# A change to a kernel

A Trainium2 kernel in raw Bass. Each change is traced through the code before it is run; then its result is given, and at the end why.

## The inputs

From the reference program:

~~~python
D_MODEL = 1024
BATCH = 1
SEQ = 512
DEPTH = 2
GLA_HEADS = 4
GLA_DK = 64
GLA_DV = 128
GLA_GATE_RANK = 16
GLA_TAU = 16.0
GLA_CHUNK = 64
MLSTM_HEADS = 4
MLSTM_DH = 128
MLSTM_CONV = 4
MLSTM_CHUNK = 64
SB_HEADS = 8
SB_DH = 64
SB_BLOCK = 128
DIL_PAIRS = ((128, 1), (512, 4), (2048, 16))
DIL_HEADS_PER_GROUP = 4
DIL_DH = 64
DIL_HEADS = len(DIL_PAIRS) * DIL_HEADS_PER_GROUP
N_REL_BUCKETS = 32
REL_MAX_DIST = 2048
D_FF = ((8 * D_MODEL + 3 * 256 - 1) // (3 * 256)) * 256
LN_EPS = 1e-5
RES_ALPHA = (2 * DEPTH) ** 0.25
OUT_BETA = (8 * DEPTH) ** -0.25
ADA_SCALE = 0.1
NEG_INF = -1e30
N_EVEN = (DEPTH + 1) // 2
N_ODD = DEPTH // 2
GLA_QK = GLA_HEADS * GLA_DK
GLA_V = GLA_HEADS * GLA_DV
ML_W = MLSTM_HEADS * MLSTM_DH
AB_SPLITS = (GLA_QK, GLA_QK, GLA_V, GLA_V, GLA_GATE_RANK, 2 * ML_W, ML_W, MLSTM_HEADS, MLSTM_HEADS, ML_W)
AB_IN = sum(AB_SPLITS)
AB_OUT = GLA_V + ML_W
SB_W = SB_HEADS * SB_DH
DIL_W = DIL_HEADS * DIL_DH
CD_IN = sum(CD_SPLITS)
def setup_inputs(seed: int = 0) -> dict:
    key = jax.random.key(seed)
    ks = jax.random.split(key, 22)
    nrm = lambda k, shape, s: jax.random.normal(k, shape, jnp.float32) * s
    d = D_MODEL
    return {
        'x': nrm(ks[0], (BATCH, SEQ, d), 1.0),
        'c': nrm(ks[1], (BATCH, d), 1.0),
        'ada_w': nrm(ks[2], (DEPTH, d, 6 * d), ADA_SCALE * d ** -0.5),
        'ada_b': nrm(ks[3], (DEPTH, 6 * d), 0.01),
        'ln_g': 1.0 + nrm(ks[4], (DEPTH, 2, d), 0.02),
        'ln_b': nrm(ks[5], (DEPTH, 2, d), 0.02),
        'ab_w_in': nrm(ks[6], (N_EVEN, d, AB_IN), d ** -0.5),
        'gla_wa_up': nrm(ks[7], (N_EVEN, GLA_GATE_RANK, GLA_QK), GLA_GATE_RANK ** -0.5),
        'gla_ba': nrm(ks[8], (N_EVEN, GLA_QK), 0.1),
        'gla_norm_g': 1.0 + nrm(ks[9], (N_EVEN, GLA_V), 0.02),
        'ml_conv_w': nrm(ks[10], (N_EVEN, MLSTM_CONV, 2 * ML_W), MLSTM_CONV ** -0.5),
        'ml_conv_b': nrm(ks[11], (N_EVEN, 2 * ML_W), 0.01),
        'ml_b_i': nrm(ks[12], (N_EVEN, MLSTM_HEADS), 0.1),
        'ml_b_f': jnp.linspace(3.0, 6.0, MLSTM_HEADS)[None, :] + nrm(ks[13], (N_EVEN, MLSTM_HEADS), 0.1),
        'ml_norm_g': 1.0 + nrm(ks[14], (N_EVEN, ML_W), 0.02),
        'ab_w_out': nrm(ks[15], (N_EVEN, AB_OUT, d), OUT_BETA * AB_OUT ** -0.5),
        'cd_w_in': nrm(ks[16], (N_ODD, d, CD_IN), d ** -0.5),
        'rel_bias': nrm(ks[17], (N_REL_BUCKETS, DIL_HEADS), 0.5),
        'cd_w_out': nrm(ks[18], (N_ODD, CD_OUT, d), OUT_BETA * CD_OUT ** -0.5),
        'ffn_w1': nrm(ks[19], (DEPTH, d, D_FF), d ** -0.5),
        'ffn_w3': nrm(ks[20], (DEPTH, d, D_FF), d ** -0.5),
        'ffn_w2': nrm(ks[21], (DEPTH, D_FF, d), OUT_BETA * D_FF ** -0.5),
    }
def setup_inputs(seed=0):
    import zlib
    import numpy as np
    out = dict(_drawn_inputs(seed))
    spreads = {}
    factors = {'ada_b': 4.543,
     'gla_wa_up': 3.403,
     'gla_ba': 8.0,
     'gla_norm_g': 141.75,
     'ml_conv_b': 8.0,
     'ml_b_i': 200.0,
     'ml_norm_g': 155.636,
     'rel_bias': 4.95}
    for name, (base, spread) in spreads.items():
        noise = np.random.default_rng([zlib.crc32(name.encode()), seed]).standard_normal(out[name].shape)
        drawn = base * np.exp(spread * noise) if base else spread * noise
        out[name] = jnp.asarray(drawn.astype(out[name].dtype))
    for name, factor in factors.items():
        out[name] = (out[name] * factor).astype(out[name].dtype)
    return out
~~~

## The kernel

This version passes the check below. Parts that the changes do not touch are left out, as marked.

~~~python
from contextlib import ExitStack
import numpy as np
import concourse.bass as bass
from concourse import mybir
ALU = mybir.AluOpType
ACT = mybir.ActivationFunctionType
F32 = mybir.dt.float32
F32R = mybir.dt.float32r
U32 = mybir.dt.uint32
P = 128
D = 1024
S = 512
KC = D // P
TB = S // P
# ... lines 15 to 18 left out
ALPHA = 4 ** 0.25
EPS = 1e-5
TAU = 16.0
NEG = -1e30
SLOT = 1024
RAW = 4
RING = 4
CONV_RING = 6
DIL = ((128, 1), (512, 4), (2048, 16))
RES = 4
# ... lines 29 to 32 left out
def stage_table():
    table, n = {}, 0
    def add(name, count):
        nonlocal n
        table[name] = (n, count)
# ... lines 38 to 48 left out
    for layer in (0, 1):
# ... lines 50 to 58 left out
                add(f"out1{p}", 2)
        add(f"ffn{layer}", 4 * (FC // 2))
        for p in range(4):
# ... lines 62 to 71 stand in the diff
            n += STAGES[name][1]
        elif name[-1] == "0":
            table[wide] = (n, OUT_K[wide])
            n += OUT_K[wide]
    return table, n
SLOTS, N_USED = slot_table()
# ... lines 78 to 95 left out
C_N = 642
M_RESET, M_SEL, M_SAME, M_CAUSAL, M_WAUP = 0, 512, 1024, 1152, 1280
M_N = 1536
# ... lines 99 to 114 left out
V_C = 0
V_ADAB = V_C + KC
V_LNG = V_ADAB + 96
V_LNB = V_LNG + 32
V_BA = V_LNB + 32
# ... lines 120 to 124 left out
V_N = V_BF + 1
# ... lines 126 to 128 left out
def build_program(nc, wstream, astream, xT, vecs, const, const0, wa_up, dsel, rel, ln_rows, out):
    ctx = ExitStack()
    sems = {}
    def sem(name):
        if name not in sems:
            sems[name] = ctx.enter_context(nc.semaphore(name))
        return sems[name]
    place = [16512]
    def at(name, shape, dt=F32, offset=None):
        size = int(np.prod(shape[1:])) * 4
        size = (size + 31) // 32 * 32
        if offset is None:
            offset = place[0]
            place[0] += size
        return nc.alloc_sbuf_tensor_at(name, shape, dt, offset=offset)
    xa = at("xa", [P, KC, TB, P])
    x_in = xa[:].rearrange("q n t c -> q n (t c)")
    hi_at = place[0]
    h_hi = at("h_hi", [P, KC, S], F32R)
    h_lo = at("h_lo", [P, KC, S], F32R)
    raw = at("raw", [P, RAW, SLOT])
    w_hi = at("w_hi", [P, RING, SLOT], F32R)
    w_lo = at("w_lo", [P, RING, SLOT], F32R)
    ada_raw_at = place[0]
    ada_raw = at("ada_raw", [P, 2, SLOT])
    ada_acc = at("ada_acc", [P, SLOT])
    tmp = at("tmp", [P, 2, S])
    cst = at("cst", [P, C_N])
    vec = at("vec", [P, V_N])
    c_act = at("c_act", [P, KC])
    mod = at("mod", [P, 12, KC])
    scl = at("scl", [P, 4, KC])
    bia = at("bia", [P, 4, KC])
# ... lines 162 to 165 left out
    stats2 = at("stats2", [P, 16, 6])
    mv2 = at("mv2", [P, 16, 2])
    cols = at("cols", [P, 6, 16])
# ... lines 169 to 174 stand in the diff
        assert arena + (col + int(np.prod(shape[1:]))) * 4 <= 229344, (name, arena)
        return at(name, shape, dt, offset=arena + 4 * col)
    hid_hi = ar("hid_hi", [P, FC, S], 0, F32R)
    hid_lo = ar("hid_lo", [P, FC, S], FC * S, F32R)
    gate_mixer = ar("gate_mixer", [P, D], 8192)
# ... lines 180 to 186 stand in the diff
    vb = ar("vb", [P, TB, 4, 129], 6144)
    qk = ar("qk", [P, KC, S], 8208)
    q_in = ar("q_in", [P, 2, S], 12304)
# ... lines 190 to 195 left out
    t1, t2, t3, scan_b = (ar(n, [P, 2, S], 1024 * i) for i, n in enumerate(("gate_t1", "gate_t2", "gate_t3", "scan_b")))
    a_low = ar("a_low", [16, S], 18960)
# ... lines 198 to 202 left out
    mcon = ar("mcon", [P, M_N], 23008 - M_N)
# ... lines 204 to 224 left out
    ps = ctx.enter_context(nc.psum_tensor("ps", [P, 8, S], F32))
# ... lines 226 to 229 left out
    H_BASE = {"in": 0, "cat0": 8, "norm0": 16, "norm1": 32, "cat1": 48, "norm2": 54, "norm3": 0}
    full_count = [0]
    out_free = []
    uses = []
    where = {}
    def use(name, free, last_slot=None, own=1):
        i = len(uses)
        full = []
        for b in range(2):
            if b < own or last_slot is None:
                full_count[0] += 1
                full.append(("bank_full", full_count[0]))
            else:
                full.append(("slot_done", last_slot + 1))
# ... lines 244 to 252 stand in the diff
        use(name + "+", free1, last(name))
    def vgroup(name):
# ... lines 255 to 261 stand in the diff
    vgroup("vb")
    group("ra", [("ra_ready", 2)], [("ra_ready", 4)])
# ... lines 264 to 286 left out
    def pair(name):
        return 2 * uses[where[name]][0]
    def wait_full(eng, name, b):
        s, v = uses[where[name]][1][b]
        eng.wait_ge(sem(s), v)
    def wait_pair(eng, name):
        i = where[name]
        if i >= 2:
            for s, v in uses[i - 2][2]:
                eng.wait_ge(sem(s), v)
# ... lines 297 to 299 left out
    def tile_of(n, width=P):
        return slice(n * width, (n + 1) * width)
    eps_col = vec_eps[:]
# ... lines 303 to 306 left out
    AV_BANK = (7, 7, 7, 3)
# ... lines 308 to 310 left out
    v_dst = {
# ... lines 312 to 317 left out
    def v_src(name, tb):
        part, b = (name, tb) if tb < 2 else (name + "+", tb - 2)
        bank = ps[:, pair(part) + b, :]
        if name == "vb":
            return bank.rearrange("q (h d) -> q h d", h=4)
        if name[:2] == "vd":
            return (bank[:, 0:256] if name == "vd1" else bank).rearrange("q (a b d) -> q a b d", b=2, d=64)
        return bank
# ... lines 326 to 330 left out
        h, part = score_step(s)
# ... lines 332 to 358 left out
        return ps[:, 4 * hf + n // 2, 256 * (n % 2):256 * (n % 2) + 256]
    def gate_row(i):
# ... lines 361 to 366 stand in the diff
            return wstream[STAGES[name][0] + i]
        panel_size = len(panel_slots(OUT_K[name])) * P * SLOT
        start = (STAGES[name + "0"][0] + i // 4) * P * SLOT + i % 4 * 256
        return bass.AP(wstream.tensor, start, [[SLOT, P], [panel_size, 4], [1, 256]])
# ... lines 371 to 394 stand in the diff
            source = slot_source(s)
            dst = raw[:, s % RAW, :]
            if len(source.shape) == 3:
                dst = dst.rearrange("q (a x) -> q a x", a=4)
            sp.dma_start(dst, source).then_inc(sem(f"raw_landed{s % RAW}"), 16)
# ... lines 400 to 403 left out
        def gate_in(i):
            sp.wait_ge(sem(f"gate_stored{i}"), 16)
            sp.dma_start(gate_row(i).rearrange("q a b c -> q a (b c)"), bass.AP(row_dram.tensor, (6 + i) * D, [[0, P], [256, 4], [1, 256]])).then_inc(sem("gate_landed"), 16)
        def ln_in(i):
            sp.wait_ge(sem("ln_stored"), 32)
            sp.dma_start(ln_rows2[:], bass.AP(row_dram.tensor, i * D, [[0, P], [3 * D, 2], [1, D]])).then_inc(sem("ln_landed"), 16)
        def load_ada(i):
# ... lines 411 to 426 stand in the diff
        gate_in(0)
        ln_in(0)
        for s in range(s0, s0 + 4):
            load(s)
        with sp.Fori(1, FC // 2) as j:
            for u in range(4):
                sp.wait_ge(sem("w_lo_ready"), 4 * j + (s0 + u - RAW + 1))
                sp.dma_start(raw[:, (s0 + u) % RAW, :], wstream[bass.ds(4 * j + (s0 + u + store_of("ffn0")), 1)].rearrange("s p n -> p (s n)")
                             ).then_inc(sem(f"raw_landed{(s0 + u) % RAW}"), 16)
                sp.wait_ge(sem("ada_step"), 4 * j + (36 + u - 1))
# ... lines 437 to 447 left out
                sp.wait_ge(sem("slot_done"), d0)
# ... lines 449 to 452 left out
        sp.wait_ge(sem("slot_done"), d0 + FC)
# ... lines 454 to 468 left out
                sp.wait_ge(sem("w_lo_ready"), 4 * j + (s1 + u - RAW + 1))
# ... lines 470 to 477 left out
                sp.wait_ge(sem("slot_done"), d1)
                gate_in(3)
                sp.dma_start(rows_gb[:], ln_rows).then_inc(sem("in_rows"), 16)
        for tb in range(TB):
# ... lines 482 to 485 left out
    def _(pool):
# ... lines 487 to 489 left out
                                    ALU.subtract).then_inc(sem("w_lo_ready"), 1)
# ... lines 491 to 497 left out
    def _(act):
# ... lines 499 to 502 left out
                act.wait_ge(sem("slot_done"), s - RING + 1)
            nc.scalar.activation(w_hi[:, slot, :], raw[:, slot, :], ACT.Copy).then_inc(sem("w_hi_ready"), 1)
        def hi_until(n):
            for s in range(done[0], min(n, N_USED)):
                to_hi(s, s % RING, s >= RING)
            done[0] = max(done[0], min(n, N_USED))
        def ahead(name):
            hi_until(SLOTS[name][0] + SLOTS[name][1] + RING - 1)
        def hi_of_chunk(e, n):
            act.wait_ge(sem("h_tmp_ready"), e + 1)
            nc.scalar.activation(h_hi[:, n, :], tmp[:, e % 2, :], ACT.Copy).then_inc(sem("h_hi_ready"), 1)
        def warm_sqrt():
# ... lines 515 to 525 stand in the diff
        def v_blocks(name, dst):
            for tb in (0, 2):
# ... lines 528 to 533 stand in the diff
        nc.scalar.preload_act_table_set("natural_log_exp_and_others")
        act.wait_ge(sem("row_step"), 2)
# ... lines 536 to 543 stand in the diff
            nc.scalar.activation(t1[:, p, :], t1[:, p, :], ACT.Exp).then_inc(step, 1)
        for p in range(2):
            act.wait_ge(step, p + 1)
            nc.scalar.activation(t1[:, p, :], t1[:, p, :], ACT.Ln, bias=1.0).then_inc(step, 1)
        for p in range(2):
            act.wait_ge(prep, 2 * p + 6)
            nc.scalar.activation(t1[:, p, :], scan_b[:, p, :], ACT.Exp, scale=1 / TAU).then_inc(step, 1)
            nc.scalar.activation(dec[:, p, :], scan_b[:, p, CHUNK - 1::CHUNK], ACT.Exp, scale=1 / TAU)
            nc.scalar.activation(t3[:, p, :], scan_b[:, p, :], ACT.Exp, scale=-1 / TAU).then_inc(step, 1)
# ... lines 553 to 562 stand in the diff
            for b in range(2):
                ch = 2 * p + b
                wait_full(act, name, b)
                if ch >= CONV_RING:
                    act.wait_ge(sem("conv_done"), ch - CONV_RING + 1)
# ... lines 568 to 582 stand in the diff
            for i in range(4):
                hi_until(SLOTS[name][0] + i + RING)
                x_chunk((0 if name == "ra" else 4) + i)
            ahead(name)
            for tb in range(TB):
                part, b = (name, tb) if tb < 2 else (name + "+", tb - 2)
                wait_full(act, part, b)
                nc.scalar.activation(og[:, tb, col:col + S], ps[:, pair(part) + b, :], func).then_inc(sem(f"{name}_ready"), 1)
# ... lines 591 to 593 left out
        def ml_weights(h):
# ... lines 595 to 599 left out
            for j in range(TB):
                bias = a_col[:, j * 4 + h:j * 4 + h + 1]
# ... lines 602 to 628 left out
            act.wait_ge(sem("h_tmp_ready"), e + 1)
# ... lines 630 to 656 left out
        def ffn(layer):
            s0 = SLOTS[f"ffn{layer}"][0]
            f0 = uses[where[f"gate{layer}_0"]][1][0][1]
            gate = pair(f"gate{layer}_0")
            def step(j, first=False):
# ... lines 662 to 664 left out
                    act.wait_ge(*((sem("bank_full"), 2 * j + f0) if b == 0 else (sem("slot_done"), 4 * j + (s0 + 2))))
                    if first:
                        act.wait_ge(sem("h_ready"), H_BASE[f"norm{2 * layer}"] + 2 * KC)
# ... lines 668 to 683 left out
        def qk_panel(part):
# ... lines 685 to 687 left out
            src = ps[:, pair(part), :]
# ... lines 689 to 694 left out
        for part in ("qc0", "qc1", "kc0", "kc1"):
# ... lines 696 to 718 left out
        for i, part in enumerate(FILL):
# ... lines 720 to 726 left out
                act.wait_ge(sem("ada_step"), 12 * KC)
# ... lines 728 to 740 left out
        def dil_exp(h, kind):
            act.wait_ge(sem("nm_ready"), 1)
            for t in range(TB):
                i = nc.scalar.activation(lgs[kind][:, h, t, :], lgs[kind][:, h, t, :], ACT.Exp,
                                         bias=nm[:, kind, TB * t + h:TB * t + h + 1])
# ... lines 746 to 762 left out
    def _(pe):
        def slot_waits(s):
            pe.wait_ge(sem("w_hi_ready"), s + 1)
            pe.wait_ge(sem("w_lo_ready"), s + 1)
        def mm3(o, w_h, w_l, x_h, x_l, start, stop):
            pe.matmul(o, w_h, x_l, start=start, stop=False)
            pe.matmul(o, w_h, x_h, start=False, stop=False)
            return pe.matmul(o, w_l, x_h, start=False, stop=stop)
        def wpart(w, s, kk, b):
            return w[:, s % RING, kk * 256 + b * P:kk * 256 + (b + 1) * P]
        def turn(i, hf):
            if i == 0 and hf == 0:
                pe.wait_ge(sem("mod_ready"), 5)
# ... lines 776 to 783 left out
        def out_rows(i, name, nk, x_h, x_l, ready, first_wait=None):
# ... lines 785 to 804 left out
                m.then_inc(sem("slot_done"), 1)
# ... lines 806 to 812 left out
                        m.then_inc(sem("slot_done"), 1)
# ... lines 814 to 820 left out
        def halves(i, jobs):
            for hf in range(2):
                part = half_of(hf)
                for q, (name, first) in enumerate(jobs):
                    if hf == 0:
                        wait_pair(pe, name)
                    for u in range(2):
# ... lines 828 to 830 left out
                        for b in range(2):
                            for kk in range(4):
                                k = 4 * u + kk
                                if q == 0 and b == 0:
                                    pe.wait_ge(sem("h_ready"), H_BASE[f"norm{i}"] + KC * hf + k + 1)
                                m = mm3(ps[:, pair(name) + b, part], wpart(w_hi, s, kk, b), wpart(w_lo, s, kk, b),
                                        h_hi[:, k, part], h_lo[:, k, part], k == 0, k == KC - 1)
                                if hf and b == 0 and k == KC - 1:
                                    m.then_inc(sem("bank_full"), 1)
                        if hf:
# ... lines 841 to 853 stand in the diff
                        if ready and b == 0:
                            pe.wait_ge(sem(ready[0]), ready[1] + k + 1)
                        m = mm3(ps[:, bank + b, :], wpart(w_hi, s, kk, b), wpart(w_lo, s, kk, b), x_h[:, k, :], x_l[:, k, :],
                                k == 0, k == nk - 1)
                        if b == 0 and k == nk - 1:
                            m.then_inc(sem("bank_full"), 1)
                m.then_inc(sem("slot_done"), 1)
        def group(name, kk_n, width, beside=None):
            first, count = SLOTS[name]
            wait_pair(pe, name)
            for i in range(count):
                s = first + i
                slot_waits(s)
                for tb in range(TB):
                    part, b = (name, tb) if tb < 2 else (name + "+", tb - 2)
                    if i == 0 and tb == 2:
                        wait_pair(pe, part)
                    o = ps[:, pair(part) + b, 0:width]
                    tokens = slice(tb, S, RES) if name == "vd0" else tile_of(tb)
                    for kk in range(kk_n):
                        k = i * kk_n + kk
                        w = slice(kk * width, (kk + 1) * width)
                        start, stop = k == 0, k == KC - 1
                        pe.matmul(o, h_lo[:, k, tokens], w_hi[:, s % RING, w], start=start, stop=False)
                        pe.matmul(o, h_hi[:, k, tokens], w_hi[:, s % RING, w], start=False, stop=False)
                        m = pe.matmul(o, h_hi[:, k, tokens], w_lo[:, s % RING, w], start=False, stop=stop)
                    if i == count - 1 and tb < TB - 1:
                        m.then_inc(sem("bank_full"), 1)
                m.then_inc(sem("slot_done"), 1)
                if beside is not None:
                    turn_x(beside + i)
        def ada_cols(blk, bank=7):
            pe.wait_ge(sem("ada_step"), KC * (blk + 1) if isinstance(blk, int) else KC * blk + KC)
            for n in range(KC):
                m = pe.matmul(ps[:, bank, n:n + 1], ada_acc[:, tile_of(n)], one_col, start=True, stop=True)
# ... lines 889 to 921 stand in the diff
                m = pe.transpose(ps[:, 6, 16 * k + 4 * tb:16 * k + 4 * tb + 4], rows[:, r, tile_of(tb)], ident[0:4, 0:4])
        m.then_inc(sem("am_full"), 1)
        panel("qkb0", KC, h_hi, h_lo)
        for p in range(2):
            pe.wait_ge(sem("prep_dve"), 2 * p + 14)
# ... lines 927 to 930 left out
        for h in range(4):
            p, e = divmod(h, 2)
            if h == 0:
# ... lines 934 to 941 stand in the diff
            m.then_inc(sem("gla_s_full"), 1)
        panel("qkb2", KC, h_hi, h_lo)
        def chunk_sums(p):
            for c in range(NCH - 1):
                if c == 0:
                    pe.wait_ge(*((sem("gla_p_ready"), 4) if p == 0 else (sem("st_ready"), 7)))
                if c == 0:
                    pe.wait_ge(sem("v_dve"), 2)
# ... lines 950 to 953 left out
                    m.then_inc(sem("kv_full"), 1)
        chunk_sums(0)
# ... lines 956 to 961 stand in the diff
            if tb == 3:
                pe.wait_ge(sem("o_done"), 1)
# ... lines 964 to 988 left out
                pe.wait_ge(sem("qk_ready"), KC)
# ... lines 990 to 998 left out
                pe.wait_ge(sem("v_dve"), 4)
# ... lines 1000 to 1025 left out
                pe.wait_ge(sem("h_tmp_ready"), e - 1)
# ... lines 1027 to 1034 left out
        pe.wait_ge(sem("mod_ready"), 4)
        out_rows(0, "out0", KC, h_hi, h_lo, ("h_ready", H_BASE["cat0"]), ("h_tmp_ready", H_BASE["cat0"] + KC))
        def ffn(layer):
            s0 = SLOTS[f"ffn{layer}"][0]
            i = where[f"gate{layer}_0"]
            def step(j):
# ... lines 1041 to 1053 left out
                                    m.then_inc(sem("bank_full"), 1)
                        m.then_inc(sem("slot_done"), 1)
# ... lines 1056 to 1062 left out
                pe.wait_ge(sem("mod_ready"), 10)
# ... lines 1064 to 1077 left out
        pe.wait_ge(sem("mod_ready"), 11)
# ... lines 1079 to 1108 left out
                pe.wait_ge(sem("mod_ready"), 12)
# ... lines 1110 to 1112 left out
                pe.wait_ge(sem("h_tmp_ready"), H_BASE["cat1"] + 2)
# ... lines 1114 to 1118 left out
        for i, part in enumerate(FILL):
# ... lines 1120 to 1157 left out
        for kind in range(2):
            for t in range(TB):
                src = m_rows[:, t:S:RES] if kind == 0 else m_rows[:, tile_of(t)]
# ... lines 1161 to 1183 left out
        pe.wait_ge(sem("h_tmp_ready"), H_BASE["cat1"] + 4)
# ... lines 1185 to 1191 left out
        pe.wait_ge(sem("h_tmp_ready"), H_BASE["cat1"] + 6)
# ... lines 1193 to 1195 left out
    def _(dve):
        chain = [0]
        V = nc.vector
        def link(ins):
            chain[0] += 1
            ins.then_inc(sem("dve_chain"), 1)
            dve.wait_ge(sem("dve_chain"), chain[0])
        def vcol(c, n=1):
            return vec[:, c:c + n]
        def lo_of_chunk(e, n):
            dve.wait_ge(sem("h_hi_ready"), e + 1)
            V.tensor_tensor(h_lo[:, n, :], tmp[:, e % 2, :], h_hi[:, n, :].bitcast(F32), ALU.subtract).then_inc(sem("h_ready"), 1)
        def tmp_free(e):
            if e >= 2:
                dve.wait_ge(sem("h_ready"), e - 1)
        def ada_slot(i, src, first):
            k = i % KC
            if first:
                if i:
                    dve.wait_ge(sem("ada_step"), i)
                V.tensor_scalar(ada_acc[:], src, c_act[:, k:k + 1], None, ALU.mult).then_inc(sem("ada_step"), 1)
            else:
                dve.wait_ge(sem("ada_step"), i)
                V.scalar_tensor_tensor(ada_acc[:], src, c_act[:, k:k + 1], ada_acc[:], ALU.mult, ALU.add
                                       ).then_inc(sem("ada_step"), 1)
        def mod_block(blk, bank=7):
            dve.wait_ge(sem("ada_cols"), blk + 1)
            V.tensor_tensor(mod[:, blk, :], ps[:, bank, 0:KC], vcol(V_ADAB + blk * KC, KC), ALU.add).then_inc(sem("mod_ready"), 1)
        def ada_block(blk, before=True, ks=range(KC)):
            if blk > 2 and before:
                mod_block(blk - 1)
            for k in ks:
                i = KC * blk + k
                dve.wait_ge(sem(f"ada_landed{i % 2}"), 16 * ((i - 16) // 2 + 1))
                ada_slot(i, ada_raw[:, i % 2, :], k == 0)
        def gate_col(i):
            dve.wait_ge(sem("mod_ready"), (3, 6, 9, 12)[i])
            V.tensor_scalar(gate1[:, i, :], mod[:, (2, 5, 8, 11)[i], :], 1.0, None, ALU.add).then_inc(sem("gate_ready"), 1)
        def derive(i, blk_shift, blk_scale, ln):
            if ln is None:
                V.tensor_scalar(scl[:, i, :], mod[:, blk_scale, :], 1.0, None, ALU.add)
                link(V.tensor_copy(bia[:, i, :], mod[:, blk_shift, :]))
                return
# ... lines 1239 to 1271 stand in the diff
        V.tensor_tensor(rows[:, 1, :], rows[:, 2, :], rows[:, 1, :], ALU.subtract).then_inc(sem("row_step"), 1)
        V.tensor_scalar(rows[:, 0, :], ips, vec[32:36, V_BI:V_BI + 1], None, ALU.add).then_inc(sem("row_step"), 1)
        prep = sem("prep_dve")
        dve.wait_ge(sem("row_act"), 2)
        link(V.tensor_tensor(rows[:, 2, :], rows[:, 2, :], rows[:, 1, :], ALU.subtract))
        link(V.tensor_tensor_scan(rows[:, 1, :], rows[:, 2, :], rows[:, 2, :], 0.0, ALU.add, ALU.min))
        link(V.tensor_tensor(rows[:, 0, :], rows[:, 0, :], rows[:, 1, :], ALU.subtract))
# ... lines 1279 to 1295 stand in the diff
        for p in range(2):
            dve.wait_ge(sem("prep_act"), p + 3)
            V.tensor_tensor(t2[:, p, :], t2[:, p, :], t1[:, p, :], ALU.subtract).then_inc(prep, 1)
            dve.wait_ge(prep, 2 * p + 5)
            V.tensor_tensor_scan(scan_b[:, p, :], mcon[:, M_RESET:M_RESET + S], t2[:, p, :], 0.0, ALU.mult, ALU.add).then_inc(prep, 1)
        for p in range(2):
            dve.wait_ge(prep, 2 * p + 6)
            b3 = scan_b[:, p, :].rearrange("q (c t) -> q c t", t=CHUNK)
            V.tensor_tensor(t2[:, p, :].rearrange("q (c t) -> q c t", t=CHUNK),
# ... lines 1305 to 1320 stand in the diff
        V.tensor_copy(a_col, ps[:, 6, 0:16]).then_inc(sem("am_copied"), 1)
        def conv(p):
            for b in range(2):
                ch = 2 * p + b
                dve.wait_ge(sem("conv_in"), ch + 1)
                if ch >= 2:
                    dve.wait_ge(sem("qk_ready"), ch - 1)
# ... lines 1328 to 1334 left out
                V.scalar_tensor_tensor(y, q_raw[:, ch % CONV_RING, 0:S], tap(0), y, ALU.mult, ALU.add).then_inc(sem("conv_done"), 1)
# ... lines 1336 to 1343 left out
        def states(p):
            for c in range(NCH - 1):
                dve.wait_ge(sem("kv_full"), 2 * p + (1 if c < 4 else 2))
                if c:
                    dve.wait_ge(sem("st_ready"), 7 * p + c)
                for e in range(2):
# ... lines 1350 to 1352 left out
                        i = V.tensor_copy(st[r, p, 0, :], kv)
                    else:
                        i = V.scalar_tensor_tensor(st[r, p, c, :], st[r, p, c - 1, :], dec[r, p, c:c + 1], kv, ALU.mult, ALU.add)
# ... lines 1356 to 1367 stand in the diff
                dve.wait_ge(sem("ra_ready"), TB)
            for h in range(4):
# ... lines 1370 to 1390 left out
                dve.wait_ge(sem("qk_ready"), KC)
# ... lines 1392 to 1446 left out
            V.tensor_scalar(tmp[:, e % 2, :], ps[:, 4 + n % 2, :], vcol(V_GN + n), None, ALU.mult).then_inc(sem("h_tmp_ready"), 1)
# ... lines 1448 to 1453 left out
            dve.wait_ge(sem("h_ready"), max(H_BASE[f"norm{i}"], e - 3))
# ... lines 1455 to 1457 left out
                            ).then_inc(sem("h_tmp_ready"), 1)
# ... lines 1459 to 1462 left out
                            ).then_inc(sem("h_ready"), 1)
# ... lines 1464 to 1471 left out
            dve.wait_ge(sem("mod_ready"), (5, 8, 11)[i])
# ... lines 1473 to 1524 left out
                    dve.wait_ge(*((sem("bank_full"), 2 * j + f0) if b == 0 else (sem("slot_done"), 4 * j + (s0 + 4))))
# ... lines 1526 to 1541 left out
                            dve.wait_ge(sem("ada_step"), 8 * it + (40 + k))
                            V.scalar_tensor_tensor(ada_acc[:], ada_raw[:, k % 2, :], c_act[:, k:k + 1], ada_acc[:], ALU.mult,
                                                   ALU.add).then_inc(sem("ada_step"), 1)
                        else:
                            V.tensor_scalar(ada_acc[:], ada_raw[:, 0, :], c_act[:, 0:1], None, ALU.mult
                                            ).then_inc(sem("ada_step"), 1)
                    step(2 * it + (u + 1))
                dve.wait_ge(sem("ada_cols"), it + 6)
                V.tensor_tensor(mod[:, bass.ds(it + 5, 1), :].rearrange("p o t -> p (o t)"), ps[:, 7, 0:KC],
                                vec[:, bass.ds(KC * it + (V_ADAB + 5 * KC), KC)], ALU.add).then_inc(sem("mod_ready"), 1)
# ... lines 1552 to 1601 left out
            V.tensor_copy(tmp[:, e % 2, :], src).then_inc(sem("h_tmp_ready"), 1)
            lo_of_chunk(e, n)
        softplus(0)
        for i, part in enumerate(FILL):
# ... lines 1606 to 1655 left out
                            ).then_inc(sem("h_tmp_ready" if h % 2 else "dil_out"), 1)
# ... lines 1657 to 1675 left out
    def panel(name, a, nk):
        first = STAGES[name][0]
        for i, (k0, n) in enumerate(panel_slots(nk)):
            s[first + i, :, :n * 256] = tiles(a[k0 * P:(k0 + n) * P], n, 256)
    def group(name, a, kk, width):
        first, count = STAGES[name]
        for i in range(count):
            s[first + i] = tiles(a[i * kk * P:(i + 1) * kk * P], kk, width)
    ab, cd = w["ab_w_in"][0], w["cd_w_in"][0]
    narrow = np.zeros((D, P), np.float32)
# ... lines 1686 to 1697 left out
    for layer, wo, nk in ((0, w["ab_w_out"][0], KC), (1, w["cd_w_out"][0], 6)):
# ... lines 1699 to 1737 left out
    const, const0 = constants()
# ... lines 1739 to 1759 left out
~~~

## The check

Each version is built for the chip and then run in the instruction-level simulator with its race detector on. The run must end, and the outputs must be finite and agree with the reference within bounds. A version can fail by a data race, a semaphore race, a deadlock, NaN or inf, wrong values, a read of memory that it has not written, or a refusal by the build. The simulator fills memory that was never written with NaN and refuses most reads of bytes that still belong to an earlier tile. The race detector takes semaphore waits and drains, with what follows from them, as order. Queue order serves between TensorE's matmuls and transposes, except in the row-tile case below; on another engine it does not order a compute instruction's write after an earlier compute instruction's read, whatever the distance. It also counts as data races, when nothing orders them, two engines on one PSUM bank and 32-partition quadrant, reads included; two matmuls from different row tiles of one tiling mode into one bank and quadrant; and two Pool instructions in which different Q7 cores both read or both write the same 16 partitions, the cores being counted from each operand's start partition. A wait on an engine's compute instruction covers its earlier compute instructions. Most reads of SBUF or PSUM bytes last written under another tensor's name are refused, padding included.

## Change 1, to the kernel above

~~~diff
--- before.py
+++ after.py
@@ -62,10 +62,13 @@
             add(f"down{layer}{p}", len(panel_slots(FC)))
     return table, n
 STAGES, N_SLOTS = stage_table()
+FIRST = (("va", 0), ("qa", 0), ("va", 1), ("va", 2), ("qa", 1), ("va", 3))
 OUT_K = {"out0": KC, "down0": FC, "out1": 6, "down1": FC}
 def slot_table():
-    table, n = {}, 0
+    table, n = {}, len(FIRST)
     for name in STAGES:
+        if name in ("va", "qa"):
+            continue
         wide = name[:-1]
         if wide not in OUT_K:
             table[name] = (n, STAGES[name][1])
@@ -169,6 +172,7 @@
     vec_eps = at("vec_eps", [P, 1])
     nmr = at("nmr", [P, TB])
     warm = at("warm", [P, 1])
+    ones = at("ones", [P, 1])
     arena = place[0]
     assert arena + 22528 * 4 <= 229344, arena
     def ar(name, shape, col, dt=F32):
@@ -180,7 +184,7 @@
     ln_rows2 = ar("ln_rows2", [P, 2, D], 9216)
     gate_ffn = at("gate_ffn", [P, KC, S], offset=hi_at)
     row_dram = nc.dram_tensor("row_scratch", (10, D), F32, kind="Internal").ap()
-    ada_first = ar("ada_first", [P, 16, SLOT], 0)
+    ada_first = ar("ada_first", [P, 4, KC, 2, 256], 0)
     rows_gb = at("rows_gb", [P, 2, D], offset=hi_at + KC * S * 4)
     og = ar("og", [P, TB, D], 0)
     va = ar("va", [P, TB, S], 4096)
@@ -244,9 +248,10 @@
         uses.append((i % 2, full, free))
         where[name] = i
     def last(name):
+        if name == "va":
+            return len(FIRST) - 1
         first, n = SLOTS[name]
         return first + n - 1
-    use("narrow", [("low_ready", 1), ("row_step", 3)], 0)
     V_FREE = {"va": 0, "vb": 1, "vc": 2, "vd0": 3, "vd1": 4}
     def group(name, free0, free1):
         use(name, free0, last(name), own=2)
@@ -255,7 +260,7 @@
         i = V_FREE[name]
         group(name, [("v_act", 2 * i + 1), ("v_dve", 2 * i + 1)], [("v_act", 2 * i + 2), ("v_dve", 2 * i + 2)])
     vgroup("va")
-    use("qa", [("prep_dve", 12)], last("qa"))
+    use("narrow", [("low_ready", 1), ("row_step", 3)], last("narrow"))
     use("ka", [("prep_dve", 16)], last("ka"))
     for p in range(4):
         use(f"qkb{p}", [("conv_in", 2 * p + 2)], last(f"qkb{p}"))
@@ -361,6 +366,9 @@
         g = gate_mixer[:].rearrange("q (a x) -> q a x", a=4) if i % 2 == 0 else gate_ffn[:, 0:4, 256:512]
         return g.rearrange("q a (b c) -> q a b c", c=P)
     def slot_source(s):
+        if s < len(FIRST):
+            name, i = FIRST[s]
+            return wstream[STAGES[name][0] + i]
         name = next(n for n in SLOTS if SLOTS[n][0] <= s < SLOTS[n][0] + SLOTS[n][1])
         i = s - SLOTS[name][0]
         if name not in OUT_K:
@@ -371,24 +379,22 @@
     def store_of(name):
         return STAGES[name][0] - SLOTS[name][0]
     block = ctx.enter_context(nc.Block())
-    ADA_AFTER = {5: 2, 23: 3, 35: 4}
-    ROWS_AFTER = 14
+    ADA_BESIDE = {14: (16,), 15: (17,), 18: (18,), 19: (19,), 20: (20, 21), 21: (22,), 22: (23,), 23: (24,), 24: (25,),
+                  26: (26, 27), 27: (28, 29), 28: (30, 31), 35: range(32, 40)}
+    ROWS_AFTER, GATE_AFTER = 10, 31
     @block.sync
     def _(sp):
         sp.dma_start(vec[:], vecs).then_inc(sem("in_vec"), 16)
-        for q in range(4):
-            sp.dma_start(ada_first[:, 4 * q:4 * q + 4, :],
-                         astream[4 * q:4 * q + 4].rearrange("s p n -> p s n")).then_inc(sem(f"in_ada{q}"), 16)
-            if q == 1:
-                sp.dma_start(cst[:], const).then_inc(sem("in_const"), 16)
-            if q == 3:
-                sp.dma_start(x_in[:, 0:4, :], xT[0:4 * P].rearrange("(k p) t -> p k t", p=P)).then_inc(sem("in_x0"), 16)
-        sp.dma_start(raw[:, 0, :], wstream[0]).then_inc(sem("raw_landed0"), 16)
-        sp.dma_start(x_in[:, 4:8, :], xT[4 * P:].rearrange("(k p) t -> p k t", p=P)).then_inc(sem("in_x1"), 16)
-        for s in range(1, RAW):
-            sp.dma_start(raw[:, s, :], wstream[s]).then_inc(sem(f"raw_landed{s}"), 16)
-        sp.dma_start(mcon[:, 0:M_WAUP], const0).then_inc(sem("in_mcon"), 16)
-        sp.dma_start(mcon[0:16, M_WAUP:M_N], wa_up).then_inc(sem("in_mcon"), 16)
+        def load_pair(p, k0, n):
+            for k in range(k0, k0 + n, 4):
+                kn = min(4, n)
+                for blk in range(2):
+                    sp.dma_start(ada_first[:, p, k:k + kn, blk, :],
+                                 bass.AP(astream.tensor, (blk * KC + k) * P * SLOT + p * 256, [[SLOT, P], [P * SLOT, kn], [1, 256]])
+                                 ).then_inc(sem(f"in_ada{p}_{k}"), 16)
+        def load_x(p):
+            sp.dma_start(x_in[:, 2 * p:2 * p + 2, :], xT[2 * p * P:2 * (p + 1) * P].rearrange("(k p) t -> p k t", p=P)
+                         ).then_inc(sem(f"in_x{p}"), 16)
         def load(s):
             if s >= RAW:
                 sp.wait_ge(sem("w_lo_ready"), s - RAW + 1)
@@ -411,16 +417,29 @@
             if i >= 18:
                 sp.wait_ge(sem("ada_step"), i - 1)
             sp.dma_start(ada_raw[:, i % 2, :], astream[i]).then_inc(sem(f"ada_landed{i % 2}"), 16)
+        for k in range(0, KC, 2):
+            load_pair(0, k, 2)
+        load_x(0)
+        load(0)
+        load(1)
+        for p in range(1, 4):
+            load_pair(p, 0, KC)
+            load_x(p)
+            for s in ((), (2,), (3, 4), (5,))[p]:
+                load(s)
+        sp.dma_start(cst[:], const).then_inc(sem("in_const"), 16)
+        sp.dma_start(mcon[:, 0:M_WAUP], const0).then_inc(sem("in_mcon"), 16)
+        sp.dma_start(mcon[0:16, M_WAUP:M_N], wa_up).then_inc(sem("in_mcon"), 16)
         s0 = SLOTS["ffn0"][0]
-        for s in range(RAW, s0):
+        for s in range(len(FIRST), s0):
             load(s)
-            if s in ADA_AFTER:
-                for k in range(KC):
-                    load_ada(KC * ADA_AFTER[s] + k)
+            for i in ADA_BESIDE.get(s, ()):
+                load_ada(i)
             if s == ROWS_AFTER:
                 for col, row in ((V_LNG, 0), (V_LNB, 3)):
                     sp.dma_start(bass.AP(row_dram.tensor, row * D, [[1, P], [P, 3 * KC]]), vec[:, col:col + 3 * KC],
                                  allow_slow_non_contiguous=True).then_inc(sem("ln_stored"), 16)
+            if s == GATE_AFTER:
                 gate_out(0)
         sp.wait_ge(sem("ml_s_full"), 4)
         sp.wait_ge(sem("num_full"), 4)
@@ -515,11 +534,21 @@
             nc.scalar.activation(warm[:], eps_col, ACT.Sqrt)
         act.wait_ge(sem("in_vec"), 16)
         nc.scalar.activation(c_act[:], vec[:, V_C:V_C + KC], ACT.Silu).then_inc(sem("c_ready"), 1)
-        for n in range(KC):
-            hi_of_chunk(H_BASE["in"] + n, n)
-            if n % 2:
-                hi_until(n // 2 + 1)
-        hi_until(RING)
+        def x_scaled(n):
+            if n % 2 == 0:
+                act.wait_ge(sem("first_mod"), n // 2 + 1)
+                act.wait_ge(sem(f"in_x{n // 2}"), 16)
+            if n >= 2:
+                act.wait_ge(sem("h_ready"), n - 1)
+            nc.scalar.activation(tmp[:, n % 2, :], x_in[:, n, :], ACT.Identity, scale=scl[:, 0, n:n + 1], bias=mod[:, 0, n:n + 1]
+                                 ).then_inc(sem("h_tmp_ready"), 1)
+        for p in range(4):
+            for n in (2 * p, 2 * p + 1):
+                x_scaled(n)
+                hi_of_chunk(H_BASE["in"] + n, n)
+                if p == 0:
+                    hi_until(n + 1)
+            hi_until((3, 5, 6, 8)[p])
         def x_chunk(n):
             act.wait_ge(sem("x_turned"), n + 1)
             nc.scalar.activation(xa[:, n, :, :].rearrange("q t c -> q (t c)"), ps[:, 7, :], ACT.Copy).then_inc(sem("xa_ready"), 1)
@@ -528,6 +557,7 @@
                 part = name if tb == 0 else name + "+"
                 wait_full(act, part, 0)
                 nc.scalar.activation(dst(tb), v_src(name, tb), ACT.Copy).then_inc(sem("v_act"), 1)
+        v_blocks("va", v_dst["va"])
         ahead("narrow")
         wait_full(act, "narrow", 0)
         nc.scalar.activation(a_low[:], ps[0:16, pair("narrow"), :], ACT.Copy).then_inc(sem("low_ready"), 1)
@@ -536,8 +566,7 @@
         nc.scalar.activation(rows[:, 1, :], rows[:, 1, :], ACT.Exp).then_inc(sem("row_act"), 1)
         act.wait_ge(sem("row_act"), 1)
         nc.scalar.activation(rows[:, 1, :], rows[:, 1, :], ACT.Ln, bias=1.0).then_inc(sem("row_act"), 1)
-        ahead("va")
-        v_blocks("va", v_dst["va"])
+        hi_until(SLOTS["ka"][0] + RING)
         step, prep = sem("prep_act"), sem("prep_dve")
         for p in range(2):
             act.wait_ge(prep, 2 * p + 2)
@@ -553,10 +582,13 @@
         for p in range(2):
             act.wait_ge(prep, p + 9)
             nc.scalar.activation(t2[:, p, :], t2[:, p, :], ACT.Exp, scale=1 / TAU).then_inc(step, 1)
-        ahead("qa")
         ahead("ka")
         act.wait_ge(sem("am_copied"), 1)
         nc.scalar.activation(em_col, ps[:, 6, 16:32], ACT.Exp, scale=-1.0).then_inc(sem("em_ready"), 1)
+        def conv_silu(p):
+            for ch in (2 * p, 2 * p + 1):
+                act.wait_ge(sem("conv_done"), ch + 1)
+                nc.scalar.activation(qk[:, ch, :], tmp[:, ch % 2, :], ACT.Silu).then_inc(sem("qk_ready"), 1)
         for p in range(4):
             name = f"qkb{p}"
             ahead(name)
@@ -568,15 +600,15 @@
                 else:
                     act.wait_ge(sem("pads_ready"), 1)
                 nc.scalar.activation(q_raw[:, ch % CONV_RING, 3:3 + S], ps[:, pair(name) + b, :], ACT.Copy).then_inc(sem("conv_in"), 1)
-            for b in range(2):
-                ch = 2 * p + b
-                act.wait_ge(sem("conv_done"), ch + 1)
-                nc.scalar.activation(qk[:, ch, :], tmp[:, b, :], ACT.Silu).then_inc(sem("qk_ready"), 1)
             if p == 0:
                 for k in range(2):
                     act.wait_ge(sem("kd_full"), k + 1)
                     nc.scalar.activation(kdt[:, :, k, :], ps[:, 4 + k, :].rearrange("q (t d) -> q t d", t=TB), ACT.Copy
                                          ).then_inc(sem("kd_ready"), 1)
+            else:
+                conv_silu(p - 1)
+        hi_until(SLOTS["vb"][0] + RING)
+        conv_silu(3)
         ahead("vb")
         v_blocks("vb", v_dst["vb"])
         for name, func, col in (("ra", ACT.Silu, 0), ("ob", ACT.Sigmoid, S)):
@@ -841,13 +873,15 @@
                             m.then_inc(sem("slot_done"), 1)
                     if hf == 0 and q == 0:
                         turn(i, 1)
-        def panel(name, nk, x_h, x_l, ready=None):
+        def panel(name, nk, x_h, x_l, ready=None, between=None):
             wait_pair(pe, name)
             first = SLOTS[name][0]
             bank = pair(name)
             for i, (k0, n) in enumerate(panel_slots(nk)):
                 s = first + i
                 slot_waits(s)
+                if i == 1 and between:
+                    between()
                 for b in range(2):
                     for kk in range(n):
                         k = k0 + kk
@@ -889,33 +923,69 @@
             m.then_inc(sem("ada_cols"), 1)
         def turn_x(n):
             if n == 0:
-                pe.wait_ge(sem("st_ready"), 14)
+                pe.wait_ge(sem("mod_ready"), 3)
             else:
                 pe.wait_ge(sem("xa_ready"), n)
             for tb in range(TB):
                 m = pe.transpose(ps[:, 7, tile_of(tb)], x_in[:, n, tile_of(tb)], ident)
             m.then_inc(sem("x_turned"), 1)
+        def first_cols(p):
+            pe.wait_ge(sem("first_step"), KC * (p + 1))
+            for blk in range(2):
+                for c in range(2):
+                    a = 512 * (p % 2) + 256 * blk + P * c
+                    m = pe.matmul(ps[:, 6 + p % 2, 2 * blk + c:2 * blk + c + 1], ada_acc[:, a:a + P], ones[:], start=True, stop=True)
+            m.then_inc(sem("first_cols"), 1)
+        def first_va(k):
+            s = (0, 2, 3, 5)[k // 2]
+            w = slice(k % 2 * S, (k % 2 + 1) * S)
+            for tb in range(TB):
+                o = ps[:, tb, :]
+                tokens = tile_of(tb)
+                pe.matmul(o, h_lo[:, k, tokens], w_hi[:, s % RING, w], start=k == 0, stop=False)
+                pe.matmul(o, h_hi[:, k, tokens], w_hi[:, s % RING, w], start=False, stop=False)
+                m = pe.matmul(o, h_hi[:, k, tokens], w_lo[:, s % RING, w], start=False, stop=k == KC - 1)
+                if k == KC - 1 and tb < TB - 1:
+                    m.then_inc(sem("bank_full"), 1)
+            if k % 2:
+                m.then_inc(sem("slot_done"), 1)
+        def first_qa(k):
+            s = (1, 4)[k // 4]
+            for b in range(2):
+                m = mm3(ps[:, 4 + b, :], wpart(w_hi, s, k % 4, b), wpart(w_lo, s, k % 4, b), h_hi[:, k, :], h_lo[:, k, :],
+                        k == 0, k == KC - 1)
+            if k % 4 == 3:
+                m.then_inc(sem("slot_done"), 1)
+        assert pair("va") == 0 and pair("va+") == 2
+        for p in range(4):
+            first_cols(p)
+            for k in (2 * p, 2 * p + 1):
+                pe.wait_ge(sem("h_ready"), H_BASE["in"] + k + 1)
+                for part in (first_qa, first_va) if k % 4 == 3 else (first_va, first_qa):
+                    if k in (0, 2, 4, 6):
+                        slot_waits((0, 2, 3, 5)[p])
+                    if k in (0, 4):
+                        slot_waits((1, 4)[p // 2])
+                    part(k)
+        pe.sem_inc(sem("ada_cols"), 2)
+        wait_pair(pe, "narrow")
+        s = SLOTS["narrow"][0]
+        slot_waits(s)
+        for k in range(KC):
+            m = mm3(ps[0:96, pair("narrow"), :], w_hi[:, s % RING, k * P:k * P + 96], w_lo[:, s % RING, k * P:k * P + 96],
+                    h_hi[:, k, :], h_lo[:, k, :], k == 0, k == KC - 1)
+        m.then_inc(sem("bank_full"), 1)
+        pe.wait_ge(sem("bank_full"), uses[where["narrow"]][1][0][1])
+        pe.sem_inc(sem("slot_done"), 1)
+        def gate_rows():
+            pe.wait_ge(sem("in_mcon"), 32)
+            pe.wait_ge(sem("low_ready"), 1)
+            for p in range(2):
+                m = pe.matmul(ps[:, 6 + p, :], mcon[0:16, M_WAUP + p * P:M_WAUP + (p + 1) * P], a_low[:], start=True, stop=True)
+            m.then_inc(sem("gate_full"), 1)
+        panel("ka", KC, h_hi, h_lo, between=gate_rows)
         pe.wait_ge(sem("in_const"), 16)
-        ada_cols(0)
-        pe.wait_ge(sem("mod_ready"), 1)
-        ada_cols(1)
-        slot_waits(0)
-        for k in range(KC):
-            pe.wait_ge(sem("h_ready"), H_BASE["in"] + k + 1)
-            m = mm3(ps[0:96, 0, :], w_hi[:, 0, k * P:k * P + 96], w_lo[:, 0, k * P:k * P + 96], h_hi[:, k, :], h_lo[:, k, :],
-                    k == 0, k == KC - 1)
-        m.then_inc(sem("bank_full"), 1)
-        pe.wait_ge(sem("bank_full"), 1)
-        pe.sem_inc(sem("slot_done"), 1)
-        group("va", 2, S)
-        pe.wait_ge(sem("in_mcon"), 32)
-        pe.wait_ge(sem("low_ready"), 1)
-        for p in range(2):
-            m = pe.matmul(ps[:, 4 + p, :], mcon[0:16, M_WAUP + p * P:M_WAUP + (p + 1) * P], a_low[:], start=True, stop=True)
-        m.then_inc(sem("gate_full"), 1)
-        ada_cols(2)
-        panel("qa", KC, h_hi, h_lo)
-        panel("ka", KC, h_hi, h_lo)
+        pe.wait_ge(sem("prep_dve"), 4)
         pe.wait_ge(sem("row_step"), 4)
         for k, r in ((0, 0), (1, 2)):
             for tb in range(TB):
@@ -934,8 +1004,6 @@
                 pe.wait_ge(sem("kd_ready"), 2)
             if h == 2:
                 pe.wait_ge(sem("em_ready"), 1)
-            if h == 3:
-                pe.wait_ge(sem("mod_ready"), 3)
             for tb in range(TB):
                 m = pe.matmul(ps[:, GLA_BANK[h], tile_of(tb)], k_in[64 * e:64 * e + 64, p, tile_of(tb)],
                               q_in[64 * e:64 * e + 64, p, tile_of(tb)], start=True, stop=True)
@@ -956,6 +1024,8 @@
         panel("qkb3", KC, h_hi, h_lo)
         chunk_sums(1)
         group("vb", 2, S)
+        pe.wait_ge(sem("st_ready"), 14)
+        ada_cols(2)
         group("ra", 2, S, beside=0)
         pe.wait_ge(sem("st_ready"), 14)
         for tb in range(TB):
@@ -1239,33 +1309,43 @@
             V.scalar_tensor_tensor(scl[:, i, :], mod[:, blk_scale, :], 1.0, vcol(V_LNG + ln * KC, KC), ALU.add, ALU.mult)
             link(V.scalar_tensor_tensor(bia[:, i, :], mod[:, blk_scale, :], 1.0, vcol(V_LNB + ln * KC, KC), ALU.add, ALU.mult))
             link(V.tensor_tensor(bia[:, i, :], bia[:, i, :], mod[:, blk_shift, :], ALU.add))
+        V.memset(ones[:], 1.0)
+        V.memset(eps_col, EPS).then_inc(sem("ada_step"), 2 * KC)
         dve.wait_ge(sem("c_ready"), 1)
-        for blk in range(2):
-            if blk:
-                mod_block(0)
+        def first_block(p):
+            acc = ada_acc[:, 512 * (p % 2):512 * (p % 2) + 512].rearrange("q (b x) -> q b x", b=2)
+            if p >= 2:
+                dve.wait_ge(sem("first_cols"), p - 1)
             for k in range(KC):
-                i = KC * blk + k
-                dve.wait_ge(sem(f"in_ada{i // 4}"), 16)
-                ada_slot(i, ada_first[:, i, :], k == 0)
-        mod_block(1)
-        dve.wait_ge(sem("mod_ready"), 2)
-        derive(0, 0, 1, None)
-        link(V.memset(eps_col, EPS))
-        dve.wait_ge(sem("in_x0"), 16)
-        def chunk_from(e, n, src, i):
-            tmp_free(e)
-            V.tensor_scalar(tmp[:, e % 2, :], src, scl[:, i, n:n + 1], bia[:, i, n:n + 1], ALU.mult, ALU.add
-                            ).then_inc(sem("h_tmp_ready"), 1)
-        for n in range(KC):
-            if n == 4:
-                dve.wait_ge(sem("in_x1"), 16)
-            chunk_from(n, n, x_in[:, n, :], 0)
-            if n >= 1:
-                lo_of_chunk(n - 1, n - 1)
-        lo_of_chunk(KC - 1, KC - 1)
-        V.memset(vb[:, :, :, 128:129], 1.0)
+                step = KC * p + k
+                if p == 0 and k % 2 == 0 or k % 4 == 0:
+                    dve.wait_ge(sem(f"in_ada{p}_{k}"), 32)
+                if k == 0:
+                    ins = V.tensor_scalar(acc, ada_first[:, p, k, :, :], c_act[:, k:k + 1], None, ALU.mult)
+                else:
+                    dve.wait_ge(sem("first_step"), step)
+                    ins = V.scalar_tensor_tensor(acc, ada_first[:, p, k, :, :], c_act[:, k:k + 1], acc, ALU.mult, ALU.add)
+                ins.then_inc(sem("first_step"), 1)
+        def first_mod(p):
+            n = slice(2 * p, 2 * p + 2)
+            dve.wait_ge(sem("first_cols"), p + 1)
+            link(V.tensor_tensor(mod[:, 0:2, n], ps[:, 6 + p % 2, 0:4].rearrange("q (b c) -> q b c", b=2),
+                                 vec[:, V_ADAB:V_ADAB + 2 * KC].rearrange("q (b c) -> q b c", b=2)[:, :, n], ALU.add))
+            V.tensor_scalar(scl[:, 0, n], mod[:, 1, n], 1.0, None, ALU.add).then_inc(sem("first_mod"), 1)
+        for p in range(4):
+            first_block(p)
+            first_mod(p)
+            for n in (2 * p, 2 * p + 1):
+                lo_of_chunk(H_BASE["in"] + n, n)
+        V.memset(vb[:, :, :, 128:129], 1.0).then_inc(sem("mod_ready"), 2)
+        def v_blocks(name):
+            for tb in (1, 3):
+                part = name if tb == 1 else name + "+"
+                wait_full(dve, part, 1)
+                V.tensor_copy(v_dst[name](tb), v_src(name, tb)).then_inc(sem("v_dve"), 1)
+        v_blocks("va")
         wait_full(dve, "narrow", 0)
-        fps, ips = ps[64:68, 0, :], ps[32:36, 0, :]
+        fps, ips = ps[64:68, pair("narrow"), :], ps[32:36, pair("narrow"), :]
         V.tensor_scalar(rows[:, 1, :], fps, vec[64:68, V_BF:V_BF + 1], 0.0, ALU.add, ALU.max)
         V.tensor_scalar(rows[:, 2, :], fps, vec[64:68, V_BF:V_BF + 1], 0.0, ALU.add, ALU.min).then_inc(sem("row_step"), 1)
         dve.wait_ge(sem("row_step"), 1)
@@ -1279,17 +1359,10 @@
         link(V.tensor_tensor_scan(rows[:, 3, :], rows[:, 0, :], rows[:, 0, :], 0.0, ALU.max, ALU.max))
         V.tensor_scalar(neg_g[:], rows[:, 3, :], -1.0, None, ALU.mult)
         V.tensor_tensor(rows[:, 2, :], rows[:, 1, :], rows[:, 3, :], ALU.add).then_inc(sem("row_step"), 1)
-        def v_blocks(name):
-            for tb in (1, 3):
-                part = name if tb == 1 else name + "+"
-                wait_full(dve, part, 1)
-                V.tensor_copy(v_dst[name](tb), v_src(name, tb)).then_inc(sem("v_dve"), 1)
-        ada_block(2)
-        v_blocks("va")
         dve.wait_ge(sem("gate_full"), 1)
         for p in range(2):
-            V.tensor_scalar(t1[:, p, :], ps[:, 4 + p, :], vcol(V_BA + p), 0.0, ALU.add, ALU.max)
-            V.tensor_scalar(t2[:, p, :], ps[:, 4 + p, :], vcol(V_BA + p), 0.0, ALU.add, ALU.min).then_inc(prep, 1)
+            V.tensor_scalar(t1[:, p, :], ps[:, 6 + p, :], vcol(V_BA + p), 0.0, ALU.add, ALU.max)
+            V.tensor_scalar(t2[:, p, :], ps[:, 6 + p, :], vcol(V_BA + p), 0.0, ALU.add, ALU.min).then_inc(prep, 1)
             dve.wait_ge(prep, 2 * p + 1)
             V.tensor_tensor(t1[:, p, :], t2[:, p, :], t1[:, p, :], ALU.subtract).then_inc(prep, 1)
         dve.wait_ge(sem("in_mcon"), 32)
@@ -1305,16 +1378,13 @@
                             b3[:, :, CHUNK - 1:CHUNK].to_broadcast([P, NCH, CHUNK]), b3, ALU.subtract).then_inc(prep, 1)
         for p in range(2):
             dve.wait_ge(sem("prep_act"), 2 * p + 5)
-            wait_full(dve, "qa", p)
-            V.scalar_tensor_tensor(q_in[:, p, :], ps[:, pair("qa") + p, :], 0.125, t1[:, p, :], ALU.mult, ALU.mult).then_inc(prep, 1)
+            V.scalar_tensor_tensor(q_in[:, p, :], ps[:, 4 + p, :], 0.125, t1[:, p, :], ALU.mult, ALU.mult).then_inc(prep, 1)
         for p in range(2):
             dve.wait_ge(sem("prep_act"), 2 * p + 6)
             wait_full(dve, "ka", p)
             V.tensor_tensor(k_in[:, p, :], ps[:, pair("ka") + p, :], t3[:, p, :], ALU.mult).then_inc(prep, 1)
             dve.wait_ge(sem("prep_act"), p + 9)
             V.tensor_tensor(tmp[:, p, :], ps[:, pair("ka") + p, :], t2[:, p, :], ALU.mult).then_inc(prep, 1)
-        mod_block(2)
-        gate_col(0)
         dve.wait_ge(prep, 16)
         V.memset(q_raw[:, :, 0:3], 0.0).then_inc(sem("pads_ready"), 1)
         dve.wait_ge(sem("am_full"), 1)
@@ -1356,12 +1426,17 @@
                 i.then_inc(sem("st_ready"), 1)
         dve.wait_ge(sem("am_full"), 1)
         conv(1)
+        ada_block(2, False, range(0, 2))
         states(0)
         conv(2)
+        ada_block(2, False, range(2, 4))
         states(1)
         conv(3)
+        ada_block(2, False, range(4, KC))
+        v_blocks("vb")
+        mod_block(2)
+        gate_col(0)
         ada_block(3, False)
-        v_blocks("vb")
         for tb in range(TB):
             dve.wait_ge(sem("o_full"), tb + 1)
             if tb == 0:
~~~

### Trace

1. Inventory, in diff order.
- Slot table: `FIRST` gives slots 0–5 to va and qa; the remaining stages start at 6.
- SBUF: `ones` is added, and `ada_first` becomes [P,4,KC,2,256].
- Uses: qa is dropped, va comes first, narrow follows.
- SP: `in_ada{p}_{k}`, `in_x{p}`, new load order, `ADA_BESIDE`, row store at 10, gate store at 31.
- ACT: `x_scaled`, earlier va copy, delayed `conv_silu`.
- PE: `first_cols` (banks 6/7), `first_va` (banks 0–3), `first_qa` (4/5), narrow, `gate_rows` (6/7), `ada_cols(2)` after vb.
- DVE: `first_block`, `first_mod`, block 2 split among the convs, vb copies earlier.

2. Slot numbering. va has four slots and qa two, so narrow is 6 if it still leads the stages (its old `wstream[0]` says so), and ka is 7–8 as before. `last("va")` is 5. `first_va` reads slots 0,2,3,5 and `first_qa` 1,4, which matches `FIRST`. The `slot_done` order is k=1 slot 0, k=3 qa slot 1 then va slot 2, k=5 slot 3, k=7 slot 4 then slot 5. The swap at `k % 4 == 3` keeps the counter equal to the slot order.

3. Can the opening deadlock? ACT's hi slot 4 waits `slot_done` 1 (k=1), slot 5 waits 2 (k=3), slots 6 and 7 wait 3 and 4 (k=3, k=5). PE's k=4 needs slots 3,4, converted at p=1; k=6 needs slot 5, converted at p=2 after k=3. SP's `load(4)` and `load(5)` wait `w_lo_ready` 1 and 2, both made at p=0. DVE's `first_mod(1)` needs `first_cols` 2, which PE reaches after k=0,1, needing only `h_ready` 2. Each wait points to earlier work.

4. ada data. Pair 0 has four chunks of 2 k, two DMAs each, so 32 per semaphore; pairs 1–3 use `_0` and `_4` with four k each, again 32. DVE's test (`p == 0 and k % 2 == 0 or k % 4 == 0`) names those. The source offset `(blk*KC+k)*P*SLOT + p*256` selects columns of chunks 2p, 2p+1. The accumulator half is reused at p≥2 only after `first_cols` p-1; inner steps wait `first_step` = 8p+k. `ones` is written by DVE before any `first_step`, so PE's wait covers it.

5. PSUM banks 6/7. `first_cols(2)` rewrites bank 6 after `first_step` 24, which comes behind `first_mod(0)`'s read on DVE. `gate_rows` writes 6/7 after `h_ready` 8, behind `first_mod(3)`. The am transposes into 6 wait `prep_dve` 4, by which both gate reads are over. That same wait explains the removed h==3 wait: bank 7 no longer holds block 2 at that point.

6. tmp and h. `x_scaled(n)` waits `h_ready` n-1, so chunk n-2's subtraction, which itself waited for the hi copy, has finished with tmp[n%2]. mod is linked before scl, and `first_mod` increments on scl. Both bias and scale are [P,1] fp32 columns, legal for an ACTIVATE.

7. Does q_in read qa without a wait? `wait_full(dve, "qa", p)` is gone. DVE has already run `v_blocks("va")`, waiting `bank_full` 2, incremented in `first_va(7)`, issued after `first_qa(7)`. A wait on PE covers its earlier matmuls. kd later writes 4/5 after `prep_dve` 14; the q_in reads are increments 11 and 12.

8. Full counts. va takes 1 and 2, va+ 3, narrow 4. `first_va` increments three times and narrow once; PE waits 4 before `sem_inc(slot_done)` makes 7. narrow's bank 0 waits `v_act` 1 and `v_dve` 1. ka waits va+'s frees, qkb0 waits low_ready and row_step 3, qkb1 waits prep 16. Counts agree.

9. Arena overlap. `ada_first` covers columns 0–16383. va (4096), vb's ones column and t1 are written after `h_ready` 8 or on DVE after `first_cols` 4, so every ada read is done. a_low and mcon lie above. `ones` takes 32 bytes; the exact total needs omitted allocations.

10. Counter seeds. `eps_col` adds 16 to `ada_step`, vb's memset adds 2 to `mod_ready`, PE adds 2 to `ada_cols`. `ada_slot(16)` waits 16, `ada_cols(2)` 24, `mod_block(2)` 3. The Trainium skill states compute semaphores step by 1; it gives no refusal for a larger step, and totals match. A ≥3 on `ada_cols` needs both the 2 and the matmul's 1.

11. SP against DVE. At slot 18 SP stops on `ada_step` 17, given by DVE after conv(1). conv(1) needs `conv_in` 4 and `qk_ready` 2. ACT supplies both in p=1, whose `ahead` goes to slot 15 only. In p=3 ACT needs slot 19, available once SP passes 17. Slot 20's `load_ada(20)`, `(21)` need 19 and 20, after conv(2) and states(0), whose `kv_full` PE gives after qkb2. conv(3) needs `qk_ready` 6 from `conv_silu(2)` in p=3. The chain advances.

12. Block 3. DVE's `ada_block(3)` needs slices up to 31, issued at slot 28. `load(28)` needs `w_lo_ready` 25, i.e. hi slot 24. ACT does that at the first ra turn, with `slot_done` 21 (vb done), before x_chunk(0). `turn_x(0)` needs `mod_ready` 3, given before block 3. DVE's first write of ada_acc in block 3 follows `mod_block(2)`, which waited for PE's reading.

13. Constants. cst is loaded later, and PE waits `in_const` before its first ident use; the early column sums use `ones`. The row store at 10 reads vec; `load(10)` waits `w_lo_ready` 7, which follows ACT's `in_vec` wait.

14. Bank parity. Dropping qa shifts the uses from ka to ob+ by one, exchanging pairs 0 and 2. Printed accesses go through `pair(...)`. `AV_BANK` names bank 3 literally, and its deciding lines are left out, so no fault can be read from them.

15. conv_silu delayed. conv's tmp reuse waits `qk_ready` ch-1, silu ch waits `conv_done` ch+1; the kdt copies now precede silu(0) and depend only on PE's kd_full, so nothing waits backward.

16. Weighing. No printed line leads to a fault. The riskiest new access is DVE's read of `ps[:, 4 + p, :]`, closed by the va `bank_full` wait; remaining doubt lies in fixed banks after the parity shift and in the 32 added bytes. A pass is the forecast.

Verdict before the run: it passes the check (chance of passing: 73 in 100).

### Result

The version passed the check. It also gave the right result on a Trainium2 chip.

## Why change 1 passed

A near version failed with a data race:

~~~text
RaceCondition: Single-core race (core 0)
WRITE(raw_52) without proper synchronization with prior op WRITE(raw_52) that updates raw_landed0 to 32, but this WRITE only waited on raw_landed0 >= 16. Both are SDMA packets (numbered per (queue, engine) ring, over the whole run, in the order their producers registered them): prior is packets on HWDGE queue of SP (qSPDynamicHW) engines 0,1,2,3,4,5,6,7,8,9,10,11,12,13,14,15 (#24 on engine 0); current is packets on HWDGE queue of SP (qSPDynamicHW) engines 0,1,2,3,4,5,6,7,8,9,10,11,12,13,14,15 (#30 on engine 0): same ring (engine 0), but no packet from #24 up to (not including) #30 carries DMB  [cut]
[cut]
~~~

From that version to this one:

~~~diff
--- before.py
+++ after.py
@@ -382,5 +382,5 @@
     ADA_BESIDE = {14: (16,), 15: (17,), 18: (18,), 19: (19,), 20: (20, 21), 21: (22,), 22: (23,), 23: (24,), 24: (25,),
                   26: (26, 27), 27: (28, 29), 28: (30, 31), 35: range(32, 40)}
-    ROWS_AFTER = 14
+    ROWS_AFTER, GATE_AFTER = 10, 31
     @block.sync
     def _(sp):
@@ -426,7 +426,6 @@
             load_pair(p, 0, KC)
             load_x(p)
-            load(p + 1)
-            if p > 1:
-                load(2 * p)
+            for s in ((), (2,), (3, 4), (5,))[p]:
+                load(s)
         sp.dma_start(cst[:], const).then_inc(sem("in_const"), 16)
         sp.dma_start(mcon[:, 0:M_WAUP], const0).then_inc(sem("in_mcon"), 16)
@@ -441,4 +440,5 @@
                     sp.dma_start(bass.AP(row_dram.tensor, row * D, [[1, P], [P, 3 * KC]]), vec[:, col:col + 3 * KC],
                                  allow_slow_non_contiguous=True).then_inc(sem("ln_stored"), 16)
+            if s == GATE_AFTER:
                 gate_out(0)
         sp.wait_ge(sem("ml_s_full"), 4)
~~~

The riskiest place is SP's opening order through four `raw` slots. There, `load(s)` waits only for `w_lo_ready` of `s - RAW + 1`, so each stage must be issued exactly once.

The line that does this is `for s in ((), (2,), (3, 4), (5,))[p]:`. With `load(0)` and `load(1)` before it, slots 0 to 5 are loaded once each, and `range(len(FIRST), s0)` continues at 6.

The near version issued `load(p + 1)` and, for p > 1, `load(2 * p)`. This gives 2, then 3 and 4, then 4 and 6: slot 4 twice and slot 5 never. Both `load(4)` calls write `raw[:, 0, :]` and wait `w_lo_ready` 1, which proves only that the first load (`raw_landed0` 16) was consumed. The message says exactly this: the prior write takes `raw_landed0` to 32, and the second waited only for 16. The missing slot 5 and the second load of 6 would follow; not run.

The deciding rule is in the message, and the Trainium skill agrees: one queue does not order two DMA writes to the same bytes, the completion semaphore does. In the passing version the next write of `raw` slot 0 is `load(8)`, which waits `w_lo_ready` 5, after slot 4 was consumed.

The trace in hindsight. The forecast was right. Step 3 came closest: it took `load(4)` and `load(5)` with waits 1 and 2, but never listed the opening calls to show that 0 to 5 occur once each.

Step 11 is false at "available once SP passes 17". Stage 19 is loaded after `load_ada(18)`, so SP must pass 18, which needs `ada_step` 17. DVE gives that after conv(1), so the chain still closes.

Step 3 is too narrow at "needing only `h_ready` 2". For k=0 and 1 PE also runs `slot_waits` for slots 0 and 1; ACT's `hi_until(n + 1)` at p=0 converts their high parts, so its conclusion stands.

Step 2 guessed that narrow leads the stages, step 9 could not total the space, and step 14 rested on left-out lines. The pass settles the space total and, for the simulator, the fixed banks and the semaphore steps above 1. The separate chip run gave the right result.

To carry over. When a ring's preload is regrouped, write out every stage number that the loop issues. Check that each occurs once and that the wait before a slot's reuse covers its latest earlier DMA.
